# A change to a kernel

A Trainium2 kernel in raw Bass. Each change is traced through the code before it is run; then its result is given, and at the end why.

## The inputs

From the reference program:

~~~python
D_MODEL = 1024
BATCH = 1
SEQ = 256
DEPTH = 1
ATT_HEADS = 8
ATT_HEAD_DIM = 64
ATT_WIDTH = ATT_HEADS * ATT_HEAD_DIM
MOBA_BLOCK = 256
MOBA_TOPK = 3
MOBA_QBLOCK = 16
ROPE_THETA = 10000.0
HGRN_HEADS = 4
HGRN_KEY_DIM = 128
HGRN_VAL_DIM = 128
HGRN_FDIM = HGRN_HEADS * HGRN_KEY_DIM
HGRN_VDIM = HGRN_HEADS * HGRN_VAL_DIM
HGRN_CHUNK = 64
N_EXPERTS = 32
TOP_K = 4
D_EXPERT = 1024
SWIGLU_LIMIT = 7.0
SWIGLU_ALPHA = 1.702
MOE_BLOCK = 128
RMS_EPS = 1e-6
NEG = -1e30
IN_WIDTHS = [ATT_WIDTH, ATT_WIDTH, ATT_WIDTH,
             HGRN_FDIM, HGRN_FDIM, HGRN_VDIM, HGRN_VDIM,
             D_MODEL, D_MODEL]
D_IN = sum(IN_WIDTHS)
IN_SPLITS = list(np.cumsum(IN_WIDTHS)[:-1].tolist())
kernel_name = 'hybrid_moba_hgrn2_moe_block'
_drawn_inputs = setup_inputs
def setup_inputs(seed: int = 0) -> dict:
    key = jax.random.key(seed)
    ks = jax.random.split(key, 16)
    f32 = jnp.float32
    nrm = lambda k, shape, s: jax.random.normal(k, shape, f32) * s
    return {
        'x': jax.random.normal(ks[0], (BATCH, SEQ, D_MODEL), f32),
        'norm1_w': 1.0 + nrm(ks[1], (DEPTH, D_MODEL), 0.02),
        'w_in': nrm(ks[2], (DEPTH, D_MODEL, D_IN), D_MODEL ** -0.5),
        'moba_up': nrm(ks[3], (DEPTH, ATT_WIDTH, D_MODEL), ATT_WIDTH ** -0.5),
        'hgrn_lb_logits': nrm(ks[4], (DEPTH + 1, HGRN_FDIM), 0.1),
        'hgrn_norm_w': 1.0 + nrm(ks[5], (DEPTH, HGRN_VDIM), 0.02),
        'hgrn_up': nrm(ks[6], (DEPTH, HGRN_VDIM, D_MODEL), HGRN_VDIM ** -0.5),
        'w_out': nrm(ks[7], (DEPTH, D_MODEL, D_MODEL), D_MODEL ** -0.5),
        'norm2_w': 1.0 + nrm(ks[8], (DEPTH, D_MODEL), 0.02),
        'router_w': nrm(ks[9], (DEPTH, D_MODEL, N_EXPERTS), D_MODEL ** -0.5),
        'router_b': nrm(ks[10], (DEPTH, N_EXPERTS), 0.01),
        'w_gate_up': nrm(ks[11], (DEPTH, N_EXPERTS, D_MODEL, 2 * D_EXPERT), D_MODEL ** -0.5),
        'b_gate_up': nrm(ks[12], (DEPTH, N_EXPERTS, 2 * D_EXPERT), 0.01),
        'w_down': nrm(ks[13], (DEPTH, N_EXPERTS, D_EXPERT, D_MODEL), D_EXPERT ** -0.5),
        'b_down': nrm(ks[14], (DEPTH, N_EXPERTS, D_MODEL), 0.01),
        'final_norm_w': 1.0 + nrm(ks[15], (D_MODEL,), 0.02),
    }
def setup_inputs(seed=0):
    import zlib
    import numpy as np
    out = dict(_drawn_inputs(seed))
    spreads = {}
    factors = {'hgrn_lb_logits': 3.13,
     'hgrn_norm_w': 2.697,
     'b_gate_up': 8.0,
     'b_down': 8.0,
     'final_norm_w': 2.867}
    for name, (base, spread) in spreads.items():
        noise = np.random.default_rng([zlib.crc32(name.encode()), seed]).standard_normal(out[name].shape)
        drawn = base * np.exp(spread * noise) if base else spread * noise
        out[name] = __import__('jax').numpy.asarray(drawn.astype(out[name].dtype))
    for name, factor in factors.items():
        out[name] = (out[name] * factor).astype(out[name].dtype)
    return out
~~~

## The kernel

This version passes the check below. Parts that the changes do not touch are left out, as marked.

~~~python
import concourse.bass as bass
from concourse import mybir
from contextlib import ExitStack
F32 = mybir.dt.float32
F32R = mybir.dt.float32r
I32 = mybir.dt.int32
ALU = mybir.AluOpType
ACT = mybir.ActivationFunctionType
AX = mybir.AxisListType
P = 128
T = 256
TT = T // P
D = 1024
KD = D // P
# ... lines 15 to 17 left out
E = 32
# ... lines 19 to 27 left out
PAIRS = E // 2
# ... lines 29 to 38 left out
PIECES = [(FB, 1, "dve", ("C", 0), None), (QB, 0, "dve", ("C", 1), None), (QB, 1, "dve", ("B", 1), "f0")] + \
# ... lines 40 to 47 left out
AT_PIECE = {(p[0], p[1]): n for n, p in enumerate(PIECES)}
# ... lines 49 to 84 left out
class Steps:
    def __init__(self, eng, own):
        self.eng, self.own, self.count, self.last = eng, own, {}, None
    def did(self, ins, sem=None, by=1):
        sem = self.own if sem is None else sem
        key = sem.name
        self.count[key] = self.count.get(key, 0) + by
        ins.then_inc(sem, by)
        self.last = (sem, self.count[key])
    def settle(self):
        self.eng.wait_ge(*self.last)
def hybrid_block(nc, A, out):
    ctx = ExitStack()
    with ctx:
        def sb(name, shape, dt=F32):
            return ctx.enter_context(nc.sbuf_tensor(name, shape, dt))
        def sem(name):
            return ctx.enter_context(nc.semaphore(name))
        with ExitStack() as early:
            def over(name, pages, dt=F32R):
                return early.enter_context(nc.sbuf_tensor(name, [P, 1024 * pages], dt))[:]
# ... lines 106 to 112 stand in the diff
            over("skip_s1", 4, F32)
            hi_c = over("hi_c", 4)
            over("skip_s12", 4, F32)
            hi_a = over("hi_a", 4)
            w_lo = [over(f"w_lo{s}", 4) for s in range(RING)]
            over("skip_s8", 4, F32)
            hT_hi = over("hT_hi", 2).rearrange("p (k t) -> p k t", k=KD)
            x_spare = over("x_spare", 1, F32)
            sq = rms = x_spare
            FRONT = early.enter_context(nc.sbuf_tensor("FRONT", [P, 512], F32))[:]
            MSK = early.enter_context(nc.sbuf_tensor("MSK", [P, 512], I32))[:, 0:NMASK * CHUNK]
            MSK = MSK.rearrange("p (m t) -> p m t", t=CHUNK)
# ... lines 125 to 130 stand in the diff
        with ExitStack() as later:
            later.enter_context(nc.sbuf_tensor("skip_m0", [P, 1024 * 2], F32))
            bias_parts = later.enter_context(nc.sbuf_tensor("bias_parts", [P, 1024], F32R))[:]
            later.enter_context(nc.sbuf_tensor("skip_m3", [P, 768], F32))
            pick = later.enter_context(nc.sbuf_tensor("pick", [P, 256], F32R))[:].rearrange("p (f g s) -> p f g s", f=2, g=2)
        M = sb("M", [P, 5 * 1024])
        W = sb("W", [P, SLOTS * 4096])
        B = W[:, 10 * 4096:11 * 4096]
# ... lines 139 to 148 left out
        rowtab = CST[:, 192:192 + 2 * E].rearrange("p (g e) -> p g e", g=2)
# ... lines 150 to 154 left out
        wr8 = [raw[s].rearrange("p (k n) -> p k n", k=KD) for s in range(RING)]
# ... lines 156 to 167 left out
        def mpage(n, c=1):
            if n < 4:
                return M[:, 1024 * n:1024 * (n + c)]
            at = 1024 * (n - 8 if n >= 8 else 4 * 11 + n - 4)
            return W[:, at:at + 1024 * c]
        QKT = mpage(0, 2).rearrange("p (a j t) -> p a j t", a=2, j=4)
        qT, kT = QKT[:, 0], QKT[:, 1]
        VI = mpage(2, 2).rearrange("p (a t n) -> p a t n", a=2, t=TT)
        va, ib = VI[:, 0], VI[:, 1]
        HT = mpage(4, 2).rearrange("p (k t) -> p k t", k=KD)
        HT1 = mpage(8, 2).rearrange("p (k t) -> p k t", k=KD)
        SM = mpage(6, 2)[:, 0:1536].rearrange("p (b c) -> p b c", b=4)
        reset = mpage(7)
        sig_g = mpage(6)
        def PT(h):
            if h < 5:
                return page(14, 2)[:, 384 * h:384 * h + 384]
            return mpage(3)[:, 384 * (h - 5):384 * (h - 5) + 384] if h < 7 else mpage(7)[:, 512:896]
        gb, ga = mpage(8, 2), mpage(10, 2)
        def unit_cols(j):
            return slice(1024 * (j % 2) + 512 * (j // 2), 1024 * (j % 2) + 512 * (j // 2) + 512)
# ... lines 189 to 195 stand in the diff
        hTe = mpage(0).rearrange("p (k s) -> p k s", k=KD)
        Y = mpage(1)
        gate, up = ([buf[:, 256 * n:256 * n + 256] for buf in (Z[:, 512:1024], mpage(0))] for n in range(2))
        sg = mpage(3)[:, 0:256]
# ... lines 200 to 204 left out
        sel = mpage(3)[:, 256:512].rearrange("p (t s) -> p t s", t=TT)
        selw = mpage(3)[:, 512:768].rearrange("p (t s) -> p t s", t=TT)
        wT = SELT[0:E, :]
# ... lines 208 to 233 left out
        def hi_part(where):
            buf, j = where
            if buf in ("QA", "QD"):
# ... lines 237 to 244 stand in the diff
            return whole[:, :, 256 * j:256 * j + 256]
        PS = [ctx.enter_context(nc.psum_tensor(f"PS{b}", [P, 512], F32)) for b in range(BANKS)]
# ... lines 247 to 251 left out
        def turned_mix(j):
            return bank(f"mT{j}")[:].rearrange("p (k t) -> p k t", k=4)
        x_loaded = [sem(f"x_loaded{tt}") for tt in range(TT)]
        small_loaded, lmask_loaded, n2w_loaded = sem("small_loaded"), sem("lmask_loaded"), sem("n2w_loaded")
        w_loaded = [sem(f"w_loaded{s}") for s in range(RING)]
        router_ready = sem("router_ready")
        moe_small_loaded, bias_loaded, fw_loaded = sem("moe_small_loaded"), sem("bias_loaded"), sem("fw_loaded")
        bias_hi_ready, bias_ready = sem("bias_hi_ready"), sem("bias_ready")
        bank_filled = sem("bank_filled")
        drained_by = {"act": sem("drained_by_act"), "dve": sem("drained_by_dve")}
        act_step, dve_step, pool_step = sem("act_step"), sem("dve_step"), sem("pool_step")
        pool_ready, at_moved, at_ready = sem("pool_ready"), sem("at_moved"), sem("at_ready")
# ... lines 264 to 285 left out
        mix_hi_ready = sem("mix_hi_ready")
        ya_lo_ready, o_ready, o_hi_ready = sem("ya_lo_ready"), sem("o_ready"), sem("o_hi_ready")
        first_loaded, cst_loaded, router_loaded = sem("first_loaded"), sem("cst_loaded"), sem("router_loaded")
        x_free = sem("x_free")
# ... lines 290 to 299 left out
        y_filled, y_ready, moe_done = sem("y_filled"), sem("y_ready"), sem("moe_done")
        def filled(eng, name):
            eng.wait_ge(bank_filled, AT_UNIT[name] + 1)
# ... lines 303 to 305 left out
        wi = A["w_in"].rearrange("l (k p) n -> p (l k) n", p=P)
        load_src = {"mu": A["moba_up"].rearrange("l (k p) n -> p (l k) n", p=P),
                    "hu": A["hgrn_up"].rearrange("l (k p) n -> p (l k) n", p=P)}
        wo = A["w_out"].rearrange("l (k p) n -> p (l k) n", p=P)
        load_src["wo0"], load_src["wo1"] = wo[:, :, 0:512], wo[:, :, 512:1024]
        for g in range(11):
            load_src[g] = wi[:, :, g * GROUP:(g + 1) * GROUP]
        last_unit = {FB: "f1", QB: "q1", QA: "qa1", KA: "ka1", VA: "va1", IB: "ib1", GB: "g1", GA0: "ga1",
                     GA1: "ga3", GB0: "gb1", GB1: "gb3", "mu": "mu3", "hu": "hu3", "wo0": "wo10", "wo1": "wo11"}
        wgu = A["w_gate_up"].rearrange("l e (u p k) n -> (l e) u p (k n)", p=P, k=4)
        wdn = A["w_down"].rearrange("l e (p c) n -> (l e) p (c n)", p=P)
        gu_slot = [slots(n).rearrange("p (k n) -> p k n", k=2) for n in range(SLOTS)]
        dn_slot = [slots(n).rearrange("p (k n) -> p k n", k=4) for n in range(SLOTS)]
# ... lines 319 to 325 stand in the diff
            src = wgu[e + m // 4, m % 4 // 2] if m < 8 else wdn[e + (m - 8) // 2]
# ... lines 327 to 329 left out
        def form_lo(eng, tensor_tensor, what, j):
            n = AT_PIECE[what, j]
            eng.wait_ge(hi_ready, n + 1)
            tensor_tensor(raw_part(what, j, lo=True), raw_part(what, j), hi_part(PIECES[n][3]),
                          ALU.subtract).then_inc(lo_ready[PIECES[n][2]], 1)
        block = ctx.enter_context(nc.Block())
        @block.sync
        def _(sp):
            for tt in range(TT):
                sp.dma_start(X[:, tt, :], A["x"][0, tt * P:(tt + 1) * P, :]).then_inc(x_loaded[tt], 16)
            sp.dma_start(CST[:, 0:128], A["cst"][:, 0:128]).then_inc(ident_loaded, 16)
            def load(e, j, m):
                sp.dma_start(slots(ring(j, m)), slot_src(e, m)).then_inc(slot_loaded[m], 16)
            def load_unit(e, j, m):
                sp.dma_start(slots(ring(j, m), 2), unit_src(e, m)).then_inc(slot_loaded[m], 16)
            for n, what in enumerate(LOADS):
                if what == GB0:
                    filled(sp, "L0")
                    load(0, 0, 0)
# ... lines 349 to 354 stand in the diff
                    sp.wait_ge(yb_ready, 1)
                    load(0, 0, 2)
                if n >= RING:
                    filled(sp, last_unit[LOADS[n - RING]])
                s = n % RING
                dst = wr4[s] if what in ("mu", "hu") else wr8[s]
                if n == 0:
                    sp.dma_start(dst[:, :, 0:256], load_src[what][:, :, 0:256]).then_inc(first_loaded, 16)
                    sp.dma_start(dst[:, :, 256:512], load_src[what][:, :, 256:512]).then_inc(w_loaded[s], 16)
                else:
                    sp.dma_start(dst, load_src[what]).then_inc(w_loaded[s], 16)
                if n == 1:
                    sp.dma_start(CST[:, 128:256], A["cst"][:, 128:256]).then_inc(cst_loaded, 16)
                    sp.dma_start(UCUM_ONES, A["cst"][:, 256:512]).then_inc(cst_loaded, 16)
                    sp.dma_start(FRONT, A["cst"][:, 512:]).then_inc(cst_loaded, 16)
                    sp.dma_start(MSK, A["lmask"].rearrange("p (m t) -> p m t", t=CHUNK)).then_inc(lmask_loaded, 16)
            filled(sp, "hu3")
            load(0, 0, 4)
            load(0, 0, 11)
            filled(sp, "wo10")
            for m in (3, 5):
                load(0, 0, m)
            filled(sp, "wo11")
            for m in (6, 10):
                load(0, 0, m)
            filled(sp, "lg1")
            sp.wait_ge(root2_ready, TT)
            load(0, 0, 9)
            def used(p, m):
                if m >= 8 and m % 2:
                    sp.wait_ge(y_filled, p * 2 + (m - 8) // 2 + 1)
                elif m % 4 == 3:
                    sp.wait_ge(gu_filled, (p * 2 + m // 4) * 2 + 2)
                else:
                    sp.wait_ge(weights_used, p * 8 + (m - m // 4 if m < 8 else 6 + (m - 8) // 2) + 1)
# ... lines 390 to 399 left out
            last = PAIRS - 1
# ... lines 401 to 405 left out
            for m, c0, c1, done in parts:
                if c0 == 0:
                    used(last + (m - SLOTS) // 12, (m - SLOTS) % 12)
                sp.dma_start(slots(ring(last, m))[:, 1024 * c0:1024 * c1],
                             slot_src(E - 2, m)[:, 1024 * c0:1024 * c1]).then_inc(done, 16)
            sp.wait_ge(rounds_ready, 1)
# ... lines 412 to 420 left out
            sp.wait_ge(x_free, 1)
            sp.dma_start(FW, A["final_norm_w"].unsqueeze(0).to_broadcast([P, D])).then_inc(fw_loaded, 16)
            for (tt, half), ready in (((0, 0), (out_ready, 1)), ((0, 1), (pool_scaled, 1)), ((1, 1), (out_ready, 2))):
                c = slice(512 * half, 512 * half + 512)
                sp.wait_ge(*ready)
                sp.dma_start(out[0, tt * P:(tt + 1) * P, c], OUT[:, tt, c]).then_inc(out_stored, 16)
            sp.wait_ge(out_stored, 16 * 2 * TT)
# ... lines 428 to 470 left out
        def _(se):
            st = Steps(se, act_step)
            for r0, n, name in ((0, 8, "norm1_w"), (8, 8, "hgrn_lb_logits"), (16, 4, "hgrn_norm_w")):
                se.dma_start(ROWS[r0:r0 + n, :], A[name].rearrange("a (r c) -> (a r) c", c=P)).then_inc(small_loaded, 16)
            with nc.allow_non_contiguous_dma(reason="16-byte pieces, once"):
                se.dma_start(n2w.rearrange("p (u k) -> p u k", k=4),
                             A["norm2_w"].rearrange("l (u p k) -> p (l u) k", p=P, k=4)).then_inc(n2w_loaded, 16)
# ... lines 478 to 488 left out
            def copy_out(name, dst, src=None):
                filled(se, name)
                st.did(nc.scalar.copy(dst, bank(name)[:] if src is None else src), drained_by["act"])
# ... lines 492 to 498 left out
            wait_drained(se, "rows")
# ... lines 500 to 586 left out
            for j in range(2):
# ... lines 588 to 591 left out
                st.did(nc.scalar.copy(oT[:, 512 * j:512 * j + 512], bank(f"o{j}")[:]), drained_by["act"])
# ... lines 593 to 611 left out
            for dst, src in ((RW.rearrange("p (u k) e -> p u k e", k=4), A["router_w"].rearrange("l (u p k) e -> p (l u) k e", p=P, k=4)),
                             (RB, A["router_b"].to_broadcast([P, E]))):
# ... lines 614 to 619 left out
            for j in range(2):
                filled(se, f"ya{j}")
                st.did(nc.scalar.copy(ya_hi[:, 2 * j:2 * j + 2, :].rearrange("p a t -> p (a t)"), bank(f"ya{j}")[:]),
# ... lines 623 to 628 left out
            st.did(nc.scalar.copy(o_hi.rearrange("p k t -> p (k t)"), oT), o_hi_ready)
# ... lines 630 to 632 left out
                round_hi("hu", j)
            for j in range(2):
# ... lines 635 to 641 stand in the diff
            def squares(tt, n):
                c = slice(512 * n, 512 * n + 512)
# ... lines 644 to 654 left out
            turned_out(0)
            squares(1, 0)
# ... lines 657 to 668 stand in the diff
            st.settle()
            nc.scalar.copy(nm4, nm4).then_inc(y_ready, 1)
            se.wait_ge(bias_ready, 1)
            se.dma_start(DN_B, A["b_down"][0]).then_inc(moe_small_loaded, 16)
            def expert(i, b):
                for half in range(2):
                    se.wait_ge(gate_ready, 2 * i + half + 1)
                    nc.scalar.activation(sg, gate[b], ACT.Sigmoid, scale=ALPHA).then_inc(sigm_ready, 1)
            def drain_y(i, b):
                se.wait_ge(y_filled, i + 1)
                rows = slice(64 * b, 64 * b + 64)
                nc.scalar.copy(Y[rows, 0:512], multi[0:64, :])
                nc.scalar.copy(Y[rows, 512:1024], multi[64:128, :]).then_inc(y_ready, 1)
            def pair(p, last=False):
                expert(p * 2, 0)
                se.wait_ge(selT_filled, p + 1)
                nc.scalar.copy(selT, gath[:, 0:T]).then_inc(selT_drained, 1)
                expert(p * 2 + 1, 1)
                drain_y(p * 2, 0)
                if last:
                    se.wait_ge(y_filled, p * 2 + 2)
                    nc.scalar.copy(Y[64:128, 0:512], gu[0][0:64, :]).then_inc(y_ready, 1)
# ... lines 691 to 694 left out
            with se.Fori(0, E // 2 - 1) as p:
                pair(p)
            pair(E // 2 - 1, last=True)
# ... lines 698 to 722 left out
        def _(ve):
            st = Steps(ve, dve_step)
            v = nc.vector
            def drain(name, ins):
                st.did(ins, drained_by["dve"])
# ... lines 728 to 735 left out
            drain("rows", v.tensor_copy(COLS[:, 0:20], bank("rows")[:, 0:20]))
# ... lines 737 to 744 left out
            def weighted_T(name, tt, j, w, dst):
                filled(ve, name)
                drain(name, v.tensor_tensor(dst[:, 4 * j:4 * j + 4, P * tt:P * tt + P],
# ... lines 748 to 773 left out
            def silu(j):
                ve.wait_ge(sgq_ready, j + 1)
                c = slice(512 * j, 512 * j + 512)
                drain(f"q{j}", v.tensor_tensor(qs[:, c], bank(f"q{j}")[:], sgq[:, c], ALU.mult))
# ... lines 778 to 809 left out
            def cross_differences():
                b3, dx = h3(bcum), h3(KX)
                C = CHUNK
                st.did(v.tensor_tensor(dx[:, :, C:2 * C], b3[:, :, 2 * C - 1:2 * C].to_broadcast([P, GH, C]),
                                       b3[:, :, C:2 * C], ALU.subtract), dx_ready)
            def cross_factors():
                kx, kq, k3, q3 = (h3(a) for a in (KX, KQ[0], kf, qs))
                dx = h3(KX)
                C = CHUNK
# ... lines 819 to 825 left out
            def take_level(name, m):
                filled(ve, name)
                drain(name, v.copy_predicated(AT[:, :, 0, :], MSK[:, m, :].unsqueeze(1).to_broadcast([P, 8, CHUNK]),
# ... lines 829 to 862 left out
            def softmax_max(h):
# ... lines 864 to 867 left out
                drain(f"sc{h}", v.tensor_tensor(s, bank(f"sc{h}")[:, 0:384], amask, ALU.add))
# ... lines 869 to 903 left out
            wait_drained(ve, "ya1")
            for j in range(2):
                st.did(v.tensor_tensor(ya_lo[:, 2 * j:2 * j + 2, :].rearrange("p a t -> p (a t)"), bank(f"ya{j}")[:],
                                       ya_hi[:, 2 * j:2 * j + 2, :].rearrange("p a t -> p (a t)"), ALU.subtract),
# ... lines 908 to 913 left out
            for j in range(4):
                filled(ve, f"mu{j}")
                drain(f"mu{j}", v.tensor_tensor(ga[:, unit_cols(j)], bank(f"mu{j}")[:], ga[:, unit_cols(j)], ALU.mult))
                if j == 0:
                    ve.wait_ge(o_hi_ready, 1)
                    st.did(v.tensor_tensor(o_lo.rearrange("p k t -> p (k t)"), oT, o_hi.rearrange("p k t -> p (k t)"),
                                           ALU.subtract), yb_ready)
                lo("hu", j)
            def mix(j):
                c = unit_cols(j)
                filled(ve, f"hu{j}")
                drain(f"hu{j}", v.tensor_tensor(gb[:, c], bank(f"hu{j}")[:], gb[:, c], ALU.mult))
                ve.wait_ge(drained_by["dve"], st.count[drained_by["dve"].name])
# ... lines 927 to 933 stand in the diff
            mix(1)
            lo("wo0", 1)
            mixed_lo(0)
            mix(2)
# ... lines 938 to 943 stand in the diff
                filled(ve, name)
                xs = half_rows(tt, n)
                drain(name, v.tensor_tensor(xs, bank(name)[:].rearrange("p (q k) -> p q k", k=4), xs, ALU.add))
            def turned_in(tt):
                filled(ve, f"x1T{tt}1")
                drain(f"x1T{tt}1", v.tensor_copy(HT[:, 4:8, P * tt:P * tt + P],
                                                 bank(f"x1T{tt}1")[:].rearrange("p (k t) -> p k t", k=4)))
            def chosen(tt):
# ... lines 952 to 954 left out
                filled(ve, f"lg{tt}")
                lt, g, q = lg[:, tt, :], gt[:, tt, :], eq[:, tt, :]
                drain(f"lg{tt}", v.scalar_tensor_tensor(out=lt, in0=bank(f"lg{tt}")[:, 0:E], scalar=rstd[:, tt:tt + 1], in1=RB,
# ... lines 958 to 961 left out
                v4 = top8[:, tt, TOPK - 1:TOPK].to_broadcast([P, E])
# ... lines 963 to 974 left out
            def first_places(tt):
                filled(ve, f"pos{tt}")
                st.settle()
                drain(f"pos{tt}", v.scalar_tensor_tensor(out=posm[:, tt, :], in0=bank(f"pos{tt}")[:, 0:E], scalar=1.0,
# ... lines 979 to 988 left out
            st.did(v.tensor_tensor(RW, RW, n2w.unsqueeze(2).to_broadcast([P, KD, E]), ALU.mult), router_ready)
# ... lines 990 to 1008 left out
            def select_weighted(e):
                for tt in range(TT):
                    for f in range(2):
                        ins = v.tensor_scalar(selw[:, tt, CAP * f:CAP * f + CAP], iota[:, 0:CAP],
                                              posm[:, tt, bass.ds(e + f, 1)], wts[:, tt, bass.ds(e + f, 1)],
                                              ALU.is_equal, ALU.mult)
                ins.then_inc(selw_ready, 1)
            def bias_selector(e):
                rows = rowtab[:, :, bass.ds(e, 2)].unsqueeze(3).to_broadcast([P, 2, 2, CAP])
                v.tensor_copy(pick.rearrange("p f g s -> p g f s"), rows)
            def drain_gathered(p):
                for part, src in enumerate((gath, multi if isinstance(p, int) and p == 0 else gu[0])):
                    ve.wait_ge(gath_filled, p * 2 + part + 1)
                    v.tensor_tensor(hTe[:, 4 * part:4 * part + 4, :], src[:].rearrange("p (k s) -> p k s", k=4),
# ... lines 1023 to 1038 left out
                                ALU.mult).then_inc(act_ready, 1)
            def drain_actT(i, b):
# ... lines 1041 to 1049 stand in the diff
                activate(p * 2 + 1, 1, 0)
                activate(p * 2 + 1, 1, 1)
                drain_actT(p * 2 + 1, 1)
                if not last:
                    bias_selector(e + 2)
                    drain_gathered(p + 1)
            st.did(v.tensor_copy(marks[:, 1:2], eps), gu_drained)
# ... lines 1057 to 1065 stand in the diff
            st.did(v.reduce_sum(wsum, cum, AX.X))
            st.settle()
            st.did(v.reciprocal(wrec, wsum))
            st.settle()
            st.did(v.tensor_tensor(wts, cum, wrec.unsqueeze(2).to_broadcast([P, TT, E]), ALU.mult), wts_ready)
            filled(ve, "all")
            drain("all", v.reduce_max(CM, bank("all")[:, 0:E], AX.X))
            st.settle()
            st.did(v.tensor_copy(CMI[0:1, 0:1], CM[0:1, 0:1]), rounds_ready)
            filled(ve, "wT")
            drain("wT", v.tensor_copy(wT, bank("wT")[0:E, 0:T]))
            st.settle()
            most = ve.value_load(CMI[0:1, 0:1], min_val=0, max_val=T)
            with ve.Fori(0, E // 2 - 1) as p:
                pair(p, p * 2)
            pair(E // 2 - 1, E - 2, last=True)
            ve.wait_ge(y_filled, E)
            v.tensor_copy(Y[64:128, 512:1024], gu[0][64:128, :]).then_inc(last_y_ready, 1)
            with ve.If(most > CAP):
                with ve.Fori(1, ROUNDS) as r:
                    with ve.If(most > r * CAP):
                        v.tensor_scalar(posm, posm, -float(CAP), None, ALU.add).then_inc(round_moved, 1)
                        bias_selector(0)
                        ve.wait_ge(round_moved, r)
                        select(0)
                        drain_gathered(r * (E // 2))
# ... lines 1092 to 1113 left out
        def _(pe):
            mm, tr = nc.tensor.matmul, nc.tensor.transpose
# ... lines 1116 to 1156 left out
            def wait_lo(what, j):
                who, n = lo_done(what, j)
                pe.wait_ge(lo_ready[who], n)
            def split_T(name, what, j):
                ps = begin(name)
                n = AT_PIECE[what, j]
                w_h, w_l = hi_part(PIECES[n][3]), raw_part(what, j, lo=True)
                pe.wait_ge(hi_ready, n + 1)
                for a in range(2):
                    for w, x in ((w_h, hT_hi), (w_l, hT_hi), (w_h, hT_lo)):
                        if a == 0 and w is w_l:
                            wait_lo(what, j)
# ... lines 1169 to 1174 left out
            def split(name, what, tt, hi=hT_hi, lo=hT_lo, lo_there=(hT_lo_ready, 1), kn=KD, half=0):
                ps = begin(name)
                last = AT_PIECE[what, 2 * half + 1]
                s, (buf, _) = LOADS.index(what) % RING, PIECES[last][3]
                w_h = {"A": hi_a, "B": hi_b, "C": hi_c, "D": hi_d}[buf[-1]].rearrange("p (j k n) -> p k j n", n=256, k=kn)
                w_l = w_lo[s].rearrange("p (k n) -> p k n", k=kn)[:, :, 512 * half:512 * half + 512]
                rows = slice(P * tt, P * tt + P)
                pe.wait_ge(hi_ready, last + 1)
# ... lines 1183 to 1185 left out
                wait_lo(what, 2 * half + 1)
# ... lines 1187 to 1196 left out
            def level(name):
# ... lines 1198 to 1208 left out
                C = CHUNK
# ... lines 1210 to 1315 left out
            wait_drained(pe, "ya1")
# ... lines 1317 to 1332 left out
            def mixed():
                ps = [claim("wo00"), claim("wo10")]
                n, s = AT_PIECE["wo0", 1], LOADS.index("wo0") % RING
                w_h = hi_a.rearrange("p (j k n) -> p k j n", j=2, k=KD)
                w_l = w_lo[s].rearrange("p (k n) -> p k n", k=KD)
                def high(tt, ks):
                    for k in ks:
                        mm(ps[tt][:].rearrange("p (j n) -> p j n", j=2), mix_hi[:, k, P * tt:P * tt + P], w_h[:, k],
                           start=(k == 0), stop=False)
                def rest(tt, ks):
                    for k in ks:
                        mm(ps[tt][:], mix_hi[:, k, P * tt:P * tt + P], w_l[:, k, :], start=False, stop=False)
                pe.wait_ge(hi_ready, n + 1)
                for tt in range(TT):
                    pe.wait_ge(mix_hi_ready, tt + 1)
                    high(tt, range(4))
                    wait_lo("wo0", 1)
                    rest(tt, range(4))
                turn_mix(3)
                for tt in range(TT):
                    pe.wait_ge(mix_hi_ready, tt + 3)
                    high(tt, range(4, 8))
                    rest(tt, range(4, 8))
# ... lines 1356 to 1362 stand in the diff
            def keep_clock(free_bank, cols):
                mm(free_bank[:, 0:cols], ident, rows_of(0)[:, 0:cols], start=True, stop=True)
            n, s = AT_PIECE["wo1", 1], LOADS.index("wo1") % RING
            w1_h = hi_b.rearrange("p (j k n) -> p k j n", j=2, k=KD)
            w1_l = w_lo[s].rearrange("p (k n) -> p k n", k=KD)
            def high1(ps, tt):
                pe.wait_ge(hi_ready, n + 1)
                for k in range(KD):
                    mm(ps[:].rearrange("p (j n) -> p j n", j=2), mix_hi[:, k, P * tt:P * tt + P], w1_h[:, k],
                       start=(k == 0), stop=False)
            def rest1(ps, tt):
                wait_lo("wo1", 1)
                for k in range(KD):
# ... lines 1376 to 1382 stand in the diff
                ps = claim(f"x1T{tt}{half}")
# ... lines 1384 to 1388 left out
            def logits(tt, half):
                ps = claim(f"lg{tt}") if half == 0 else bank(f"lg{tt}")
                wait_drained(pe, f"x1T{tt}{half}")
                for k in range(4 * half, 4 * half + 4):
                    ins = mm(ps[:, 0:E], HT[:, k, P * tt:P * tt + P], RW[:, k, :], start=(k == 0), stop=(k == KD - 1))
                if half:
                    end(ins, f"lg{tt}")
            def places(tt):
                ps = claim(f"pos{tt}")
                if tt:
                    mm(ps[:, 0:E], ones, mask[:, 0, :], start=True, stop=False)
                pe.wait_ge(mask_ready, tt + 1)
                end(mm(ps[:, 0:E], ucum, mask[:, tt, :], start=(tt == 0), stop=True), f"pos{tt}")
            def hidden(tt, k):
                return rows_of(tt)[:, P * k:P * k + P]
            def first_gather(tt, part):
                for a in range(4):
                    ins = mm((multi if part else gath)[:, P * a:P * a + P], hidden(tt, 4 * part + a), sel[:, tt, :],
# ... lines 1407 to 1437 left out
            def gather(p):
                pe.wait_ge(sel_ready, p + 1)
                for part, dst in enumerate((gath, gu[0])):
                    for a in range(4):
                        for tt in range(TT):
                            ins = mm(dst[:, P * a:P * a + P], hidden(tt, 4 * part + a), sel[:, tt, :],
                                     start=(tt == 0), stop=(tt == TT - 1))
                    ins.then_inc(gath_filled, 1)
            def totals():
                ps = bank("all")
                for tt in range(TT):
                    ins = mm(ps[:, 0:E], ones, mask[:, tt, :], start=(tt == 0), stop=(tt == TT - 1))
                end(ins, "all")
                ps = bank("wT")
                pe.wait_ge(wts_ready, 1)
# ... lines 1453 to 1460 stand in the diff
                return ins
            def arrived(at, m):
                r, j = at
                slot = ring(j, m)
                if m % 2 == 0:
                    pe.wait_ge(slot_loaded[m], r * (16 * PAIRS) + 16 * (j + 1))
# ... lines 1467 to 1469 left out
                else:
                    pe.wait_ge(slot_loaded[m], r * (16 * PAIRS) + 16 * (odd_loads(m, True) - PAIRS + j + 1))
                return slot
            def gate_up(at, i, m, b, opening, between=None):
                tok = slice(CAP * b, CAP * b + CAP)
                def one(half, k, slot, kk):
                    for g in range(2):
                        c = 1024 * g + 512 * half
                        ins = mm(gu[half][64 * g:64 * g + 64, :], hTe[:, k, tok], gu_slot[slot][:, kk, c:c + 512],
                                 start=(k == 0), stop=(k == KD - 1))
                    return ins
                for s in range(4):
# ... lines 1482 to 1484 left out
                    if s < 3:
# ... lines 1486 to 1490 left out
                        ins.then_inc(weights_used, 1)
                        if s == 2:
                            if opening:
                                pe.wait_ge(bias_ready, 1)
                            for half in range(2):
                                mm(gu[half][:], pick[:, b].rearrange("p g s -> p (g s)"),
                                   bias_parts[:, 512 * half:512 * half + 512], start=False, stop=False,
                                   skip_group_check=True)
# ... lines 1499 to 1507 left out
            def act_T(i, b):
# ... lines 1509 to 1511 left out
                else:
                    pe.wait_ge(y_ready, i + 1)
                if not isinstance(i, int):
                    tr((gu[1] if b else multi)[:, 0:P], act[b][:, 0:P], ident)
                for c in range(8):
                    for g in range(2):
                        rows, cols = slice(64 * g, 64 * g + 64), slice(64 * c, 64 * c + 64)
                        ins = mm((gu[1] if b else multi)[rows, cols], act[b][rows, cols], ident[rows, rows],
                                 start=True, stop=True)
                ins.then_inc(actT_filled, 1)
            def down(at, i, m, b, between=False, final=False):
                pe.wait_ge(actT_ready, i + 1)
                if b and not final:
                    pe.wait_ge(y_ready, i + 1)
                dst = gu[0] if final else multi
                for kh in range(2):
                    slot = arrived(at, m + kh)
                    for k in range(4):
                        if final and k >= 2 and (kh, k) != (0, 3):
                            pe.wait_ge(part_loaded[kh * (k - 1)], 16)
                        for n in range(2):
                            ins = mm(dst[64 * n:64 * n + 64, :], actT[b][:, 4 * kh + k, :],
# ... lines 1534 to 1538 left out
            def start_acc(n):
# ... lines 1540 to 1543 left out
                mm(acc[tt][half][:], wT[:, P * tt:P * tt + P], DN_B[:, 512 * half:512 * half + 512],
                   start=True, stop=True, skip_group_check=True)
            def add_residual():
                for tt in range(TT):
                    for n in range(2):
                        mm(acc[tt][n][:].rearrange("p (q k) -> p q k", k=4), ident, half_rows(tt, n), start=False, stop=True,
                           skip_group_check=True)
            def pair(r, j, last=False, residual=False, final=False, only=False):
                at, p, first = (r, j), r * PAIRS + j, j == 0
                i = p * 2
                opening = first and isinstance(r, int)
                pe.wait_ge(hTe_ready, 1 if opening else p * 2 + 2)
# ... lines 1556 to 1564 stand in the diff
                    for tt in range(TT):
                        ins = tr(gath[:, P * tt:P * tt + P], selw[:, tt, :], ident)
# ... lines 1567 to 1571 left out
                    if s == 3:
                        selector_T()
# ... lines 1574 to 1582 stand in the diff
                        add_residual()
                    gate_up(at, i + 1, 4, 1, False)
                down(at, i, 8, 0, between=final)
                if not final:
                    act_T(i + 1, 1)
                pe.wait_ge(selT_drained, p + 1)
                if not last:
                    gather(p + 1)
                down(at, i + 1, 10, 1, final=final)
            def last_pairs(only):
                for j in range(PAIRS - 3, PAIRS - 1):
                    pair(0, j)
                pair(0, PAIRS - 1, last=True, final=True, only=only)
                pe.wait_ge(y_ready, E + 1)
                pe.wait_ge(last_y_ready, 1)
            for j in range(PAIRS - 3):
                pair(0, j, residual=(j == PAIRS - 4))
            pe.wait_ge(rounds_ready, 1)
            most = pe.value_load(CMI[0:1, 0:1], min_val=0, max_val=T)
            with pe.If(most > CAP):
                last_pairs(False)
                with pe.Fori(1, ROUNDS) as r:
                    with pe.If(most > r * CAP):
                        pe.wait_ge(gu_drained, r * (2 * E) + 2)
                        gather(r * PAIRS)
                        for j in range(PAIRS):
                            pair(r, j, last=(j == PAIRS - 1))
                        pe.wait_ge(y_ready, (r + 1) * E + 1)
                mm(gath[:, 0:CAP], ident, ident[:, 0:CAP], start=True, stop=True).then_inc(x_free, 1)
# ... lines 1612 to 1658 left out
~~~

## The check

Each version is built for the chip and then run in the instruction-level simulator with its race detector on. The run must end, and the outputs must be finite and agree with the reference within bounds. A version can fail by a data race, a semaphore race, a deadlock, NaN or inf, wrong values, a read of memory that it has not written, or a refusal by the build. The simulator fills memory that was never written with NaN and refuses most reads of bytes that still belong to an earlier tile.

## Change 1, to the kernel above

~~~diff
--- before.py
+++ after.py
@@ -106,7 +106,8 @@
             mix_hi = over("mix_hi", 2)
             ya_hi, ya_lo = (mix_hi[:, 1024 * n:1024 * n + 1024].rearrange("p (k t) -> p k t", k=4) for n in range(2))
             mix_hi = mix_hi.rearrange("p (k t) -> p k t", k=KD)
-            mix_lo = over("mix_lo", 2).rearrange("p (k t) -> p k t", k=KD)
+            over("skip_bias", 1, F32)
+            mix_lo = [over("mix_lo1", 1).rearrange("p (k t) -> p k t", k=4)]
             over("skip_z", 1, F32)
             hi_b = over("hi_b", 4)
             hi_d = over("hi_d", 4)
@@ -125,6 +126,7 @@
             hT_lo = over("hT_lo", 2)
             o_hi, o_lo = (hT_lo[:, 1024 * n:1024 * n + 1024].rearrange("p (k t) -> p k t", k=4) for n in range(2))
             hT_lo = hT_lo.rearrange("p (k t) -> p k t", k=KD)
+            mix_lo.insert(0, over("mix_lo0", 1).rearrange("p (k t) -> p k t", k=4))
         with ExitStack() as ring:
             ring.enter_context(nc.sbuf_tensor("skip_r", [P, 1024 * (5 + 4 * 6)], F32))
             raw = [ring.enter_context(nc.sbuf_tensor(f"raw{n}", [P, 4096], F32))[:] for n in range(RING)]
@@ -189,7 +191,7 @@
         SELT = sb("SELT", [P, T])
         RW = SELT[:].rearrange("p (k e) -> p k e", k=KD)
         RB = EARLY[:, 432:432 + E]
-        bias_raw = mpage(1)
+        bias_raw = mpage(7)
         DN_B = mpage(1)[0:E, :]
         FW = X[:, 0, :]
         squares_junk = mpage(7)[:, 512:1024]
@@ -237,8 +239,10 @@
                 return {"QA": hi_a, "QD": hi_d}[buf][:, 1024 * j:1024 * j + 1024].rearrange("p (k n) -> p k n", k=4)
             return {"A": hi_a, "B": hi_b, "C": hi_c, "D": hi_d}[buf][:, 2048 * j:2048 * j + 2048].rearrange(
                 "p (k n) -> p k n", k=KD)
-        def mixed_chunk(mix, j):
-            return mix[:, 4 * (j // 2):4 * (j // 2) + 4, P * (j % 2):P * (j % 2) + P]
+        def mixed_chunk(j):
+            return mix_hi[:, 4 * (j // 2):4 * (j // 2) + 4, P * (j % 2):P * (j % 2) + P]
+        def mixed_chunk_lo(j):
+            return mix_lo[j // 2][:, :, P * (j % 2):P * (j % 2) + P]
         def raw_part(what, j, lo=False):
             s, kn = LOADS.index(what) % RING, 4 if what in ("mu", "hu") else KD
             whole = w_lo[s].rearrange("p (k n) -> p k n", k=kn) if lo else (wr4 if kn == 4 else wr8)[s]
@@ -319,7 +323,7 @@
         def ring(j, m):
             return (12 * j + m) % SLOTS
         def by_slots(j, m, first_round):
-            return not first_round or j < 3 or j == PAIRS - 1 and m >= 4
+            return not first_round or j < 3 or j == PAIRS - 1
         def odd_loads(m, first_round, pairs=PAIRS):
             return sum(1 for j in range(pairs) if by_slots(j, m - 1, first_round))
         def unit_src(e, m):
@@ -349,6 +353,11 @@
                     load(0, 0, 1)
                 if what == GB1:
                     load(0, 0, 7)
+                if what == "wo0":
+                    filled(sp, "ya1")
+                    for x in range(4):
+                        sp.dma_start(bias_raw[E * x:E * x + E, :],
+                                     A["b_gate_up"][0].rearrange("e (g n) -> g e n", g=2)[x % 2]).then_inc(bias_loaded, 16)
                 if what == "wo1":
                     sp.wait_ge(o_ready, 1)
                     load(0, 0, 8)
@@ -635,7 +644,10 @@
                 round_hi("wo0", j)
             for j in range(4):
                 filled(se, f"mT{j}")
-                st.did(nc.scalar.copy(mixed_chunk(mix_hi, j), turned_mix(j)), mix_hi_ready)
+                st.did(nc.scalar.copy(mixed_chunk(j), turned_mix(j)), mix_hi_ready)
+                if j == 1:
+                    se.wait_ge(bias_loaded, 64)
+                    st.did(nc.scalar.copy(bias_parts, bias_raw), bias_hi_ready)
             se.wait_ge(mix_step, 4)
             round_hi("wo1", 0)
             round_hi("wo1", 1)
@@ -657,12 +669,6 @@
             turned_out(1)
             squares(0, 1)
             squares(1, 1)
-            b_gu = A["b_gate_up"][0].rearrange("e (g n) -> g e n", g=2)
-            for x in range(4):
-                se.dma_start(bias_raw[E * x:E * x + E, :], b_gu[x % 2]).then_inc(bias_loaded, 16)
-            filled(se, "lg1")
-            se.wait_ge(bias_loaded, 64)
-            st.did(nc.scalar.copy(bias_parts, bias_raw), bias_hi_ready)
             se.wait_ge(lgmax_ready, 1)
             for tt in range(TT):
                 st.did(nc.scalar.activation(cum[:, tt, :], lg[:, tt, :], ACT.Exp, bias=nm4[:, tt:tt + 1]), lgexp_ready)
@@ -927,7 +933,7 @@
                 st.did(v.tensor_tensor(ga[:, c], ga[:, c], gb[:, c], ALU.add), mix_step)
             def mixed_lo(j):
                 ve.wait_ge(mix_hi_ready, j + 1)
-                drain(f"mT{j}", v.tensor_tensor(mixed_chunk(mix_lo, j), turned_mix(j), mixed_chunk(mix_hi, j), ALU.subtract))
+                drain(f"mT{j}", v.tensor_tensor(mixed_chunk_lo(j), turned_mix(j), mixed_chunk(j), ALU.subtract))
             ve.wait_ge(sig_ready, 3)
             mix(0)
             lo("wo0", 0)
@@ -938,6 +944,9 @@
             mixed_lo(1)
             mix(3)
             mixed_lo(2)
+            ve.wait_ge(bias_hi_ready, 1)
+            st.did(v.tensor_tensor(bias_parts[2 * E:4 * E], bias_raw[2 * E:4 * E], bias_parts[2 * E:4 * E], ALU.subtract),
+                   bias_ready)
             mixed_lo(3)
             def residual(tt, n):
                 name = f"wo{tt}{n}"
@@ -1041,9 +1050,11 @@
                 ve.wait_ge(actT_filled, i + 1)
                 v.tensor_copy(actT[b], (gu[1] if b else multi)[:].rearrange("p (c s) -> p c s", c=8)).then_inc(actT_ready, 1)
             def pair(p, e, last=False):
+                if last:
+                    select_weighted(e)
                 activate(p * 2, 0, 0)
-                select_weighted(e)
                 if not last:
+                    select_weighted(e)
                     select(e + 2)
                 activate(p * 2, 0, 1)
                 drain_actT(p * 2, 0)
@@ -1057,9 +1068,6 @@
             st.did(v.tensor_copy(marks[:, 2:3], eps), gu_drained)
             drain_gathered(0)
             bias_selector(0)
-            ve.wait_ge(bias_hi_ready, 1)
-            st.did(v.tensor_tensor(bias_parts[2 * E:4 * E], bias_raw[2 * E:4 * E], bias_parts[2 * E:4 * E], ALU.subtract),
-                   bias_ready)
             ve.wait_ge(lgexp_ready, TT)
             st.did(v.tensor_tensor(cum, cum, mask, ALU.mult))
             st.settle()
@@ -1356,7 +1364,7 @@
                 for tt in range(TT):
                     wait_drained(pe, f"mT{2 + tt}")
                     for k in range(KD):
-                        ins = mm(ps[tt][:].rearrange("p (j n) -> p j n", j=2), mix_lo[:, k, P * tt:P * tt + P], w_h[:, k],
+                        ins = mm(ps[tt][:].rearrange("p (j n) -> p j n", j=2), mix_lo[k // 4][:, k % 4, P * tt:P * tt + P], w_h[:, k],
                                  start=False, stop=(k == KD - 1))
                     end(ins, f"wo{tt}0")
             mixed()
@@ -1376,7 +1384,7 @@
                     mm(ps[:], mix_hi[:, k, P * tt:P * tt + P], w1_l[:, k, :], start=False, stop=False)
             def low1(ps, tt):
                 for k in range(KD):
-                    ins = mm(ps[:].rearrange("p (j n) -> p j n", j=2), mix_lo[:, k, P * tt:P * tt + P], w1_h[:, k],
+                    ins = mm(ps[:].rearrange("p (j n) -> p j n", j=2), mix_lo[k // 4][:, k % 4, P * tt:P * tt + P], w1_h[:, k],
                              start=False, stop=(k == KD - 1))
                 end(ins, f"wo{tt}1")
             def turned_x1(tt, half):
@@ -1453,8 +1461,8 @@
                 for tt in range(TT):
                     ins = tr(ps[0:E, P * tt:P * tt + P], wts[:, tt, 0:E], ident)
                 end(ins, "wT")
-            def combine():
-                for tt in range(TT):
+            def combine(tiles=range(TT)):
+                for tt in tiles:
                     for n in range(2):
                         ins = mm(acc[tt][n][:], selT[:, P * tt:P * tt + P], Y[:, 512 * n:512 * n + 512],
                                  start=False, stop=True, skip_group_check=True)
@@ -1556,9 +1564,7 @@
                 def former_sums(s):
                     if s == 1:
                         pe.wait_ge(y_ready, i + 1)
-                        ins = combine()
-                        if only:
-                            ins.then_inc(x_free, 1)
+                        combine([0])
                 gate_up(at, i, 0, 0, opening, between=former_sums if final else None)
                 def selector_T():
                     pe.wait_ge(selw_ready, p + 1)
@@ -1574,9 +1580,10 @@
                 if opening:
                     gate_up(at, i + 1, 4, 1, False, between=first_sums)
                 else:
-                    if not final:
-                        pe.wait_ge(y_ready, i + 1)
-                        combine()
+                    pe.wait_ge(y_ready, i + 1)
+                    ins = combine([1] if final else range(TT))
+                    if only:
+                        ins.then_inc(x_free, 1)
                     selector_T()
                     act_T(i, 0)
                     if residual:
~~~

### Trace

1. Hunks in order.
 - `mix_lo` becomes a list: `mix_lo1` after a one-page skip `skip_bias`, `mix_lo0` after `hT_lo`.
 - `bias_raw` goes from `mpage(1)` to `mpage(7)`.
 - `mixed_chunk` splits into a high and a low form.
 - `by_slots` now covers every m of pair 15.
 - SP gains four bias DMAs (`bias_loaded`), before the "wo0" load.
 - ACT copies `bias_parts` at j == 1 and loses its late DMAs and copy.
 - DVE subtracts the bias before `mixed_lo(3)`.
 - DVE runs `select_weighted` first in the last pair.
 - PE indexes the `mix_lo` list in `mixed` and `low1`.
 - `combine` takes tiles; the final pair does tile 0 at s == 1 and tile 1 after the first gate_up; `x_free` follows the second.

2. Addresses, in pages of 1024 floats. M is pages 0-4, W starts at page 5. Early overlay: `mix_hi` M0-1, skip M2, `mix_lo1` M3, `skip_z` M4, `hi_b` and `hi_d` W pages 0-7, skip 8-11, `hi_c` 12-15, skip 16-19, `hi_a` 20-23, `w_lo` from W page 24. `skip_r` is 5 + 24 pages, so `raw` starts there too and the low parts are formed in place. RING is in a left-out line. With RING = 3, `skip_s8` is 36-39, `hT_hi` 40-41, `x_spare` 42, FRONT and MSK 43, `hT_lo` 44-45, `mix_lo0` 46. Support for 3: `hT_lo` then coincides with HT, which is written later, and FRONT/MSK avoid `reset`. RING = 4 would put MSK on `reset` at page 47, while both serve HGRN. So `mix_lo0` is taken as `mpage(6)`, and `bias_raw` is page 47.

3. Does `mix_lo0` destroy live data? Page 46 holds `SM` and `sig_g`. Softmax scores end in the PT tiles, consumed before ya1. `sig_g`, by its name, gates o. DVE writes chunk 0 after `mix(0)` and `mix(1)`, which wait for hu0 and hu1, computed from `o_hi`, `o_lo`. Those two sit in 44-45 and are not touched while hu2 and hu3 still read them. The write therefore follows the data chain from the old contents.

4. Are low reads complete? Chunk j maps to k block j // 2, token half j % 2. For tt = 0, the low matmuls of `mixed` read `mix_lo[0][:, 0..3, 0:128]` (chunk 0) and `mix_lo[1][:, 0..3, 0:128]` (chunk 2), after `wait_drained(pe, "mT2")`. DVE drains mT0 before mT2. For tt = 1, chunks 1 and 3, after mT3. `k // 4`, `k % 4` gives 0,0; 0,3; 1,0; 1,3 at k = 0, 3, 4, 7. Dtype stays F32R. Each byte has a writer.

5. When do these pages get new owners? The last reader is `low1` for wo11. M3 (`sg`, `sel`, `pick`) was low-part space before too. Page 46 is in W's twelfth slot; the load held back until `filled(sp, "lg1")` and `root2_ready` fits that slot, and PE issues lg1 after wo11. The mapping inside `slots` is left out.

6. Bias source, page 47. SP waits `filled(sp, "ya1")`. Earlier owners there: `reset`, the tail of `SM`, `PT(7)` at 512:896. PT(7) is a PE operand of the ya matmuls, so ya1 closes it and the softmax behind it. `reset` shares bytes with SM and PT(7), so it is dead before them, except columns 896:1024, whose DVE scan precedes softmax in the code. Does o normalisation use page 47 as scratch? Those lines are left out; no printed name shows it.

7. Bias order onward. Four DMAs give 4 × 16 = 64; ACT waits `bias_loaded` 64. They write rows 0-31, 32-63, 64-95, 96-127, all 128. ACT writes `bias_parts` (M2, formerly `va`) after mT1 is filled, past ya on PE. DVE waits `bias_hi_ready` 1, then subtracts rows 64-127 in place, two SBUF inputs and output in one start quadrant. `squares_junk` overwrites page 47's half later: squares need residual sums, which DVE makes after this subtraction.

8. Can the new waits close a cycle? SP waits ya1 before loading wo0; ya1 and the PE units before it need no weights from wo0 on. ACT at j == 1 needs mT1 and the bias DMAs, neither of which needs wo1. DVE waits for ACT's j == 1, before `mixed_lo(3)`; mT3's fill needs `mix(3)`, issued earlier. `mixed` on PE waits mT2 and mT3 drains, both still reachable. No cycle.

9. Removed ACT waits. `filled(se, "lg1")` is gone, yet `lgmax_ready` follows DVE's work on lg. DN_B still goes to M1, where `mix_hi` was; that DMA follows `lgmax_ready`, beyond the last `mix_hi` reader. It no longer shares bytes with `bias_raw`. `st.settle()` on ACT still refers to the exponentials just before it.

10. `by_slots(15, 0..3)` turns true. The odd m = 1 or 3 count in round 0 goes from 3 (j = 0, 1, 2) to 4. Later rounds wait 16 × (16r + 4 − 16 + j + 1): for r = 1, j = 0 that is 16 × 5, the fifth load, consistent if SP loads pair 15 by slots. SP's choice is in left-out lines 390-405. `arrived` and `odd_loads` share the predicate; a hard-coded unit load there would leave m = 1 short. The printed text shows no such mismatch.

11. Last pair on DVE: `select_weighted(30)` rewrites `selw` before the wait inside `activate`. Is PE still transposing pair 14's `selw`? DVE ended pair 14 with `drain_actT(29, 1)`, waiting actT_filled 30, and `drain_gathered(15)`. PE issues selector_T of pair 14 before act_T(29) and completes matmuls in order. That orders the write.

12. Split combine. At s == 1 PE waits y_ready 31 (i = 30), adds tile 0 from `selT[:, 0:128]`, then tile 1 from `selT[:, 128:256]` after gate_up. ACT rewrites selT only after `selT_filled` 16, which comes from `selector_T()`, after the second combine. Y is rewritten after y_filled 31, from `down`, later still. `combine` returns `ins`, since its list is never empty. `x_free` gets one increment on either branch: here with `only`, else from the tail matmul. Other pairs keep both tiles under the same wait.

13. Weighing. No printed line gives a fault. The riskiest new access is the bias DMA into page 47 amid attention scratch, closed by `filled(sp, "ya1")`; next is the slot count of pair 15, which rests on hidden SP lines and would show as a hang. The forecast is a pass.

Verdict before the run: it passes the check (chance of passing: 77 in 100).

### Result

The version failed with a data race.

~~~text
RaceCondition: Single-core race (core 0)
READ(pick) without proper synchronization with prior op WRITE(pick) which is DVE instruction #214, but this READ is only synchronized with DVE instructions through #213.
Prior Instruction I-2306 : DVE TensorCopy out=[dt.float32r@pick_set:[[256, 128], [64, 2], [128, 2], [1, 64]]] in=[dt.float32@CST_set+192:[[256, 128], [32, 2], [1, 2], [0, 64]]] 
Current Instruction I-4272 :  PE Matmult wait:S[bias_ready]>=1 out=[dt.float32@PS4_set:[[512, 128], [1, 512]]] in=[dt.float32r@bias_parts_set:[[1024, 128], [1, 512]], dt.float32r@pick_set:[[256, 128], [1, 128]]] start_tensor_calc=False stop_tensor_calc=False tile_size=(128, 128) tile_position=(0, 0) 
~~~

## Trying a fix

The message names DVE #214, the `TensorCopy` of `bias_selector(0)` into `pick`, and the PE bias matmul of the opening pair, which waits `bias_ready` >= 1. Before the change the subtraction that raises `bias_ready` followed `bias_selector(0)`, so that wait covered both `bias_parts` and `pick`. The change moved the subtraction ahead of `mixed_lo(3)`, so its increment now says nothing of `pick`. PE is ordered only through #213, by position the last `tensor_tensor` of `drain_gathered(0)`, likely through a left-out wait on `hTe_ready`. A repair has to order PE after the selector. `pick` shares M page 3 with `mix_lo1`, so the selector cannot move up with the subtraction. Placing it just before `drain_gathered(0)` does, the order that `pair` and the later rounds already use. ACT's `bias_ready` wait before `DN_B` still stands behind `lgmax_ready`.

~~~diff
--- before.py
+++ after.py
@@ -1067,6 +1067,6 @@
             st.did(v.tensor_copy(marks[:, 1:2], eps), gu_drained)
             st.did(v.tensor_copy(marks[:, 2:3], eps), gu_drained)
+            bias_selector(0)
             drain_gathered(0)
-            bias_selector(0)
             ve.wait_ge(lgexp_ready, TT)
             st.did(v.tensor_tensor(cum, cum, mask, ALU.mult))
~~~

After the swap the selector precedes both instructions of `drain_gathered(0)`, so the wait that already reaches #213 covers it and no count changes. The earlier write of `pick` needs the reads of `mix_lo1` finished; DVE has by then waited for `lg1` and the `pos` banks, which PE fills after `low1`. A second fault may show in the left-out SP loads of pair 15 or in page 47, neither of which the first run is known to have reached in full. Chance of passing: 79 in 100.

The patched version passed the check.

The run confirms that moving `bias_selector(0)` ahead of `drain_gathered(0)` cures the race; nothing was run on a chip. The printed opening wait on `hTe_ready` now covers the selector too, though its increments are left out. The first gate_up matmuls, which do not read `pick`, now also wait for it. The forecast's "neither of which the first run is known to have reached in full" is false for page 47's bias data: the refused matmul waits `bias_ready`.

## Why change 1 failed

The Trainium skill's architecture overview decides it: the engines run in parallel and synchronise only through semaphores. The selector's copy has no increment of its own, so in the passing kernel the later `bias_ready` increment on the same FIFO queue protected `pick` as well. A chip is exposed too: the first selector matmul could read old bytes. No wait puts the selector's copy before it (not run).

The trace in hindsight. Step 7 stopped at the subtraction into `bias_parts` and did not follow its increment to the PE wait, and no step asked what else that wait protected. Step 9 checked waits around the removed ACT block, but the DVE block removed beside `bias_selector(0)` was not treated the same way. It was assumed that a wait named for the bias guards only the bias.

Two printed places show otherwise. The consumer, `mm(gu[half][:], pick[:, b].rearrange("p g s -> p (g s)"), bias_parts[...]`, reads two operands, and `bias_selector` is a bare `v.tensor_copy` with no `then_inc`.

Step 13's statement that no printed line gives a fault was therefore false. Recounting step 10's 16 × 5 and step 11's actT_filled 30 finds no error, and the patched version passed with both in place. Step 10's count is for a second round, which runs only if `most > CAP`; the printed result does not show whether it ran, and SP's loads of pair 15 are in left-out lines.

To carry over. When a change moves an instruction that increments a semaphore earlier on its queue, list every instruction that it used to follow and now precedes, whether or not that instruction raises a semaphore of its own. Then check that each conflicting access behind the wait, by the waiting instruction or a later one, is still covered by some wait.
